# A change to a kernel

A Trainium2 kernel in Tile. Each change is traced through the code before it is run; then its result is given, and at the end why.

## The inputs

From the reference program:

~~~python
D_MODEL = 1024
BATCH = 1
SEQ = 2048
DEPTH = 1
MIX_WIDTH = D_MODEL
ATT_WIDTH = MIX_WIDTH // 2
POOL_WIDTH = MIX_WIDTH - ATT_WIDTH
HEAD_DIM = 64
N_Q_HEADS = ATT_WIDTH // HEAD_DIM
N_KV_HEADS = 2
Q_PER_KV = N_Q_HEADS // N_KV_HEADS
KV_WIDTH = N_KV_HEADS * HEAD_DIM
Q_BLOCK = 128
GRID_W = 64
AXIS_ROPE_DIM = HEAD_DIM // 2
ROPE_THETA = 10000.0
POOL_WINDOWS = (2, 4, 8, 16)
N_POOL_GROUPS = len(POOL_WINDOWS)
POOL_GROUP_DIM = POOL_WIDTH // N_POOL_GROUPS
IN_PROJ_WIDTH = ATT_WIDTH + 2 * KV_WIDTH + POOL_WIDTH
D_FF = 2816
CONV_W = 3
N_MOD = 6
EPS = 1e-6
kernel_name = "hybrid_gqa_pool_convffn_adaln_block"
_drawn_inputs = setup_inputs
def setup_inputs(seed: int = 0) -> dict:
    key = jax.random.key(seed)
    ks = jax.random.split(key, 16)
    f32 = jnp.float32
    nrm = lambda k, shape, s: jax.random.normal(k, shape, f32) * s
    return {
        "x": nrm(ks[0], (BATCH, SEQ, D_MODEL), 1.0),
        "c": nrm(ks[1], (BATCH, D_MODEL), 1.0),
        "w_ada": nrm(ks[2], (DEPTH, D_MODEL, N_MOD * D_MODEL), 0.5 * D_MODEL ** -0.5),
        "b_ada": nrm(ks[3], (DEPTH, N_MOD * D_MODEL), 0.01),
        "norm1_g": 1.0 + nrm(ks[4], (DEPTH, D_MODEL), 0.02),
        "w_in": nrm(ks[5], (DEPTH, D_MODEL, IN_PROJ_WIDTH), D_MODEL ** -0.5),
        "q_norm_g": 1.0 + nrm(ks[6], (DEPTH, HEAD_DIM), 0.02),
        "k_norm_g": 1.0 + nrm(ks[7], (DEPTH, HEAD_DIM), 0.02),
        "w_pool": nrm(ks[8], (DEPTH, N_POOL_GROUPS, POOL_GROUP_DIM, POOL_GROUP_DIM), POOL_GROUP_DIM ** -0.5),
        "pool_scale": 1.0 + nrm(ks[9], (DEPTH, POOL_WIDTH), 0.1),
        "w_out": nrm(ks[10], (DEPTH, MIX_WIDTH, D_MODEL), MIX_WIDTH ** -0.5),
        "norm2_g": 1.0 + nrm(ks[11], (DEPTH, D_MODEL), 0.02),
        "w_up": nrm(ks[12], (DEPTH, D_MODEL, 2 * D_FF), D_MODEL ** -0.5),
        "conv_w": nrm(ks[13], (DEPTH, CONV_W, 2 * D_FF), CONV_W ** -0.5),
        "conv_b": nrm(ks[14], (DEPTH, 2 * D_FF), 0.01),
        "w_down": nrm(ks[15], (DEPTH, D_FF, D_MODEL), D_FF ** -0.5),
    }
def setup_inputs(seed=0):
    import zlib
    import numpy as np
    out = dict(_drawn_inputs(seed))
    spreads = {}
    factors = {'b_ada': 5.252,
     'norm1_g': 8.0,
     'q_norm_g': 8.0,
     'k_norm_g': 8.0,
     'pool_scale': 2.97,
     'norm2_g': 8.0,
     'conv_b': 34.441}
    for name, (base, spread) in spreads.items():
        noise = np.random.default_rng([zlib.crc32(name.encode()), seed]).standard_normal(out[name].shape)
        drawn = base * np.exp(spread * noise) if base else spread * noise
        out[name] = __import__('jax').numpy.asarray(drawn.astype(out[name].dtype))
    for name, factor in factors.items():
        out[name] = (out[name] * factor).astype(out[name].dtype)
    return out
~~~

## The kernel

This version passes the check below. Parts that the changes do not touch are left out, as marked.

~~~python
from contextlib import ExitStack
import numpy as np
import concourse.bass as bass
import concourse.tile as tile
from concourse import mybir
from concourse.masks import make_identity
from concourse._compat import with_exitstack
F32 = mybir.dt.float32
F32R = mybir.dt.float32r
BF16 = mybir.dt.bfloat16
AF = mybir.ActivationFunctionType
ALU = mybir.AluOpType
AX = mybir.AxisListType
PSUM = bass.MemoryType.PSUM
P = 128
T = 2048
D = 1024
KD = D // P
NH = 8
HD = 64
NKV = 2
NG = 4
D_FF = 2816
NF = D_FF // P
EPS = 1e-6
BT = 256
NB = T // BT
QC = 512
NC = T // QC
NKT = T // P
HT = 1024
SL = 342
def step(gen, n=1):
    for _ in range(n):
        try:
            next(gen)
        except StopIteration:
            return False
    return True
def drain(gen):
    for _ in gen:
        pass
@with_exitstack
def hybrid_block(ctx: ExitStack, tc: tile.TileContext, x, c, w_ada, b_ada, norm1_g, w_in,
# ... lines 45 to 47 left out
    V, S, G, PE, SP = nc.vector, nc.scalar, nc.gpsimd, nc.tensor, nc.sync
# ... lines 49 to 54 left out
    def rows(v):
        return v.rearrange("(a p) -> a p", p=P)
# ... lines 57 to 65 left out
    const = ctx.enter_context(tc.tile_pool(name="const", bufs=1))
    ident = const.tile([P, P], F32, name="ident")
    make_identity(nc, ident)
    identr = const.tile([P, P], F32R, name="identr")
    V.tensor_copy(out=identr, in_=ident)
    ones = const.tile([P, P], F32, name="ones")
    G.memset(ones, 1.0)
    onesz = const.tile([P, 192], F32, name="onesz")
    G.memset(onesz, 0.0)
    G.memset(onesz[:, 64:128], 1.0)
    onesr = const.tile([P, 192], F32R, name="onesr")
    V.tensor_copy(out=onesr, in_=onesz)
    mhalf = const.tile([P, 16], F32, name="mhalf")
    G.memset(mhalf, -0.5)
    cols = const.tile([P, 256], F32, name="cols")
    mod_c = const.tile([P, 4, KD], F32, name="mod_c")
    CC, CB, CN1, CN2, CPS, CCB, CW = 0, 8, 56, 64, 72, 76, 128
    def wcol(tap, j):
        n = tap * 44 + j
        return cols[:, CW + n:CW + n + 1] if n < 128 else cols[:, 120 + n - 128:121 + n - 128]
    def rstd_of(pool, ss, n, inv):
        r = pool.tile([P, n], F32, tag=f"rstd{n}", name="rstd", bufs=2)
        G.tensor_scalar(out=r, in0=ss, scalar1=inv, scalar2=EPS, op0=ALU.mult, op1=ALU.add)
        G.tensor_tensor(out=r, in0=r, in1=mhalf[:, 0:n], op=ALU.pow)
        return r
    with tc.tile_pool(name="p1", bufs=1) as p1, \
            tc.tile_pool(name="ps1", bufs=1, space=PSUM) as ps1:
        rows_a = p1.tile([P, P], F32, tag="rows", name="rows_a", bufs=2)
# ... lines 94 to 102 left out
        rows_b = p1.tile([P, P], F32, tag="rows", name="rows_b", bufs=2)
        SP.dma_start(out=rows_b, in_=cw[0:128])
        tp = ps1.tile([P, 512], F32, tag="tp", name="tpc", bufs=2)
        PE.transpose(out=tp[:, 0:128], in_=rows_a, identity=ident)
        PE.transpose(out=tp[:, 128:256], in_=rows_b, identity=ident)
        V.tensor_copy(out=cols, in_=tp[:, 0:256])
        cact = const.tile([P, KD], F32, name="cact")
        S.activation(out=cact, in_=cols[:, CC:CC + 8], func=AF.Silu)
        g10 = p1.tile([P, 10, HD], F32, name="g10")
        qkrow = p1.tile([P, P], F32, tag="rows", name="qkrow", bufs=2)[0:1, :]
        SP.dma_start(out=qkrow[:, 0:64], in_=q_norm_g.unsqueeze(0))
        SP.dma_start(out=qkrow[:, 64:128], in_=k_norm_g.unsqueeze(0))
        gq = ps1.tile([P, 512], F32, tag="tp", name="gq", bufs=2)
        PE.matmul(gq[:, 0:128], ones[0:1, :], qkrow, start=True, stop=True)
        for h in range(10):
            V.tensor_copy(out=g10[:, h], in_=gq[:, 0:64] if h < 8 else gq[:, 64:128])
        def big(tag):
            t = p1.tile([P, KD, BT], F32R, tag=tag, name=f"big_{tag}", bufs=2).bitcast(F32)
            t = t.rearrange("p k t -> p (k t)")
            return [t[:, 0:D], t[:, D:2 * D]]
        def small(tag, shape, dtype=F32R, bufs=1):
            t = p1.tile(shape, dtype, tag=tag, name=f"small_{tag}", bufs=bufs)
            if dtype is F32R:
                t = t.bitcast(F32)
            if len(shape) == 3:
                t = t.rearrange("p a b -> p (a b)")
            elif len(shape) == 4:
                t = t.rearrange("p a b c -> p (a b c)")
            return t[:, 0:D]
        def gen_acc(sec, acc, stage, ahead=2):
            was = []
            def load(k):
                if k < KD:
                    was.append(stage())
                    SP.dma_start(out=was[k], in_=w_ada[k * P:(k + 1) * P, sec * D:(sec + 1) * D])
# ... lines 138 to 140 left out
            for k in range(KD):
                wa = was[k]
                if k == 0:
                    V.tensor_scalar(out=acc, in0=wa, scalar1=cact[:, 0:1], scalar2=None, op0=ALU.mult)
                else:
                    V.scalar_tensor_tensor(out=acc, in0=wa, scalar=cact[:, k:k + 1], in1=acc,
                                           op0=ALU.mult, op1=ALU.add)
                load(k + ahead)
                yield
        def mod_col(sec, slot, acc):
            ps = ps1.tile([P, 512], F32, tag="pu", name=f"mc{sec}", bufs=2)
            for j in range(KD):
                PE.matmul(ps[:, j:j + 1], acc[:, j * P:(j + 1) * P], ones[:, 0:1], start=True, stop=True)
            V.tensor_tensor(out=mod_c[:, slot], in0=ps[:, 0:KD],
                            in1=cols[:, CB + 8 * sec:CB + 8 * sec + 8], op=ALU.add)
        def mod_scale(slot, cn):
            V.scalar_tensor_tensor(out=mod_c[:, slot], in0=mod_c[:, slot], scalar=1.0,
                                   in1=cols[:, cn:cn + 8], op0=ALU.add, op1=ALU.mult)
        def new_acc(sec):
            return p1.tile([P, D], F32, tag="macc", name=f"macc{sec}", bufs=1)
        def stage():
            return p1.tile([P, D], F32, tag="stage", name="stage", bufs=2)
        def gen_col(sec, slot, cn=None):
            acc = new_acc(sec)
            yield from gen_acc(sec, acc, stage)
            for _ in range(4):
                yield
            mod_col(sec, slot, acc)
            if cn is not None:
                mod_scale(slot, cn)
            yield
        def gen_row(sec, slot):
# ... lines 173 to 178 left out
            for n in range(2):
                ps = ps1.tile([P, 512], F32, tag="pu", name=f"mr{sec}_{n}", bufs=2)
                PE.matmul(ps, ones, acc[:, n * 512:(n + 1) * 512], start=True, stop=False)
                PE.matmul(ps, ones[0:1, :], brow[0:1, n * 512:(n + 1) * 512], start=False, stop=True)
                V.tensor_copy(out=acc[:, n * 512:(n + 1) * 512], in_=ps)
                yield
            if slot == 1:
                SP.dma_start(out=g_scr, in_=acc)
                return
            wss = {}
            ks = (4, 5, 6, 7, 0, 1, 2, 3)
            for i, k in enumerate(ks):
                for k_ in ks[i:i + 2]:
                    if k_ not in wss:
                        wss[k_] = stage()
                        SP.dma_start(out=wss[k_], in_=w_out[k_ * P:(k_ + 1) * P])
                yield
                ws = wss[k]
                V.tensor_tensor(out=ws, in0=ws, in1=acc, op=ALU.mult)
                wh = p1.tile([P, D], F32R, tag="woh", name=f"woh{k}", bufs=1)
                S.copy(out=wh, in_=ws)
                V.tensor_tensor(out=ws, in0=ws, in1=wh.bitcast(F32), op=ALU.subtract)
                SP.dma_start(out=wo_scr[0, k * P:(k + 1) * P], in_=wh.bitcast(F32))
                SP.dma_start(out=wo_scr[1, k * P:(k + 1) * P], in_=ws)
                yield
        hts = {}
        def gen_h(b):
            xns = []
            for t in range(2):
                tok = b * BT + t * P
                xt = p1.tile([P, D], F32, tag="xt", name=f"xt{tok}", bufs=3)
                SP.dma_start(out=xt, in_=x[tok:tok + P])
                junk = p1.tile([P, D], BF16, tag="junk", name=f"junk{tok}", bufs=1)
                ss = p1.tile([P, 1], F32, tag="ss", name=f"ss{tok}", bufs=2)
                S.activation(out=junk, in_=xt, func=AF.Square, accum_out=ss)
                r = rstd_of(p1, ss, 1, 1.0 / D)
                V.tensor_scalar(out=xt, in0=xt, scalar1=r, scalar2=None, op0=ALU.mult)
                xns.append(xt)
            yield
            h_hi = p1.tile([P, KD, BT], F32R, tag="h_hi", name=f"h_hi{b}", bufs=2)
            h_lo = p1.tile([P, KD, BT], F32R, tag="h_lo", name=f"h_lo{b}", bufs=2)
            hts[b] = (h_hi, h_lo)
            for kp in range(KD // 2):
                tp = ps1.tile([P, 2, BT], F32, tag="tp", name=f"tp{b}_{kp}", bufs=2)
                hf = p1.tile([P, 2, BT], F32, tag="hf", name=f"hf{b}_{kp}", bufs=2)
                for i in range(2):
                    k = 2 * kp + i
                    for t in range(2):
                        PE.transpose(out=tp[:, i, t * P:(t + 1) * P], in_=xns[t][:, k * P:(k + 1) * P],
                                     identity=ident)
                        yield
                for i in range(2):
                    k = 2 * kp + i
                    S.activation(out=hf[:, i], in_=tp[:, i], func=AF.Identity,
                                 scale=mod_c[:, 0, k:k + 1], bias=mod_c[:, 1, k:k + 1])
                S.copy(out=h_hi[:, 2 * kp:2 * kp + 2], in_=hf)
                V.tensor_tensor(out=h_lo[:, 2 * kp:2 * kp + 2], in0=hf,
                                in1=h_hi[:, 2 * kp:2 * kp + 2].bitcast(F32), op=ALU.subtract)
        h0 = gen_h(0)
        bufs_a = [stage(), stage()] + big("h_hi") + big("h_lo") + big("h_hi") + big("h_lo")
        acc_sc = small("woh", [P, D])
        acc_sh = new_acc(0)
        it = [0]
        def stage_a():
            it[0] += 1
            return bufs_a[(it[0] - 1) % len(bufs_a)]
        drain(gen_acc(1, acc_sc, stage_a, 8))
        step(h0)
        mod_col(1, 0, acc_sc)
        mod_scale(0, CN1)
        drain(gen_acc(0, acc_sh, stage_a, 8))
        mod_col(0, 1, acc_sh)
        wi_hi = p1.tile([P, KD, 1280], F32R, name="wi_hi")
        wi_lo = p1.tile([P, KD, 1280], F32R, name="wi_lo")
        bufs_w = [stage(), stage(), small("qst", [P, NH, P], F32), small("qhl", [P, NH, 2, HD]),
                  small("mst0", [P, NG, 264]), small("mst1", [P, NG, 264])]
        for n, c0 in enumerate((768, 896, 1024, 1152, 0, 128, 256, 384, 512, 640)):
            ws = bufs_w[n % len(bufs_w)].rearrange("p (k f) -> p k f", k=KD)
            cs = slice(c0, c0 + P)
            SP.dma_start(out=ws, in_=w_in[:, cs].rearrange("(k p) f -> p k f", p=P))
            S.copy(out=wi_hi[:, :, cs], in_=ws)
            V.tensor_tensor(out=wi_lo[:, :, cs], in0=ws, in1=wi_hi[:, :, cs].bitcast(F32), op=ALU.subtract)
            if n == 1:
                drain(h0)
        wp_hi = p1.tile([P, NG, P], F32R, name="wp_hi")
        wp_lo = p1.tile([P, NG, P], F32R, name="wp_lo")
        wps = stage()[:, 0:NG * P].rearrange("p (g d) -> p g d", g=NG)
        SP.dma_start(out=wps, in_=w_pool.rearrange("g c d -> c g d"))
        S.copy(out=wp_hi, in_=wps)
        V.tensor_tensor(out=wp_lo, in0=wps, in1=wp_hi.bitcast(F32), op=ALU.subtract)
        edge = p1.tile([P, NG, 16], F32, name="edge")
        for g in range(NG):
            w = 2 << g
            for i in range(8):
                lo_cnt = min(i + w // 2, w)
                G.memset(edge[:, g, i:i + 1], 1.0 / lo_cnt)
                t_ = T - 8 + i
                hi_cnt = min(w, T - t_ + w // 2)
                G.memset(edge[:, g, 8 + i:9 + i], 1.0 / hi_cnt)
        UW = BT + 24
        prev_u = [None] * NG
        def gen_u(b, us):
            h_hi, h_lo = hts[b]
            last = b == NB - 1
            for g in range(NG):
                u = p1.tile([P, UW], F32, tag=f"u{g}", name=f"u{b}_{g}", bufs=2 + g // 2)
                if b == 0:
                    G.memset(u[:, 0:16], 0.0)
                else:
                    G.tensor_copy(out=u[:, 0:16], in_=prev_u[g][:, BT:BT + 16])
                if last:
                    G.memset(u[:, BT + 16:BT + 24], 0.0)
                ps = ps1.tile([P, 512], F32, tag="pu", name=f"pu{b}_{g}", bufs=2)
                n = 0
                cs = slice(768 + g * P, 768 + (g + 1) * P)
                for k in range(KD):
                    for w_, h_ in ((wi_hi, h_hi), (wi_hi, h_lo), (wi_lo, h_hi)):
                        PE.matmul(ps[:, 0:BT], w_[:, k, cs], h_[:, k], start=n == 0, stop=n == 23)
                        n += 1
                        yield
                S.copy(out=u[:, 16:16 + BT], in_=ps[:, 0:BT])
                prev_u[g] = u
                us.append(u)
        def gen_qkv(b, t, chains):
            h_hi, h_lo = hts[b]
            ts_ = slice(t * P, (t + 1) * P)
            tok = b * BT + t * P
            pa = ps1.tile([P, 512], F32, tag="pq", name=f"pa{tok}", bufs=3)
            pb = ps1.tile([P, 512], F32, tag="pq", name=f"pb{tok}", bufs=3)
            n = 0
            for k in range(KD):
                for h_, w_ in ((h_hi, wi_hi), (h_hi, wi_lo), (h_lo, wi_hi)):
                    PE.matmul(pa[:, 0:384], h_[:, k, ts_], w_[:, k, 0:384], start=n == 0, stop=n == 23)
                    PE.matmul(pb[:, 0:384], h_[:, k, ts_], w_[:, k, 384:768], start=n == 0, stop=n == 23)
                    n += 1
                    yield
            raw = p1.tile([P, 10, HD], F32, tag="raw", name=f"raw{tok}", bufs=2)
            rf = raw.rearrange("p h d -> p (h d)")
            S.copy(out=rf[:, 0:384], in_=pa[:, 0:384])
            S.copy(out=rf[:, 384:640], in_=pb[:, 0:256])
            vst = p1.tile([P, NKV, P], F32R, tag="vst", name=f"vst{tok}", bufs=2)
            for a in range(NKV):
                pv = pb[:, 256 + 64 * a:320 + 64 * a]
                vh = vst[:, a, 64 - 64 * a:128 - 64 * a]
                S.copy(out=vh, in_=pv)
                V.tensor_tensor(out=vst[:, a, 64 * a:64 * a + 64], in0=pv, in1=vh.bitcast(F32),
                                op=ALU.subtract)
            SP.dma_start(out=v_scr[tok:tok + P], in_=vst.bitcast(F32))
            cs_t = p1.tile([P, 2, HD], F32, tag="rope", name=f"rope{tok}", bufs=2)
            SP.dma_start(out=cs_t, in_=rope[tok:tok + P])
            chains.append((b, tok, raw, cs_t))
        def gen_rope(b, tok, raw, cs_t, res):
            E = V if b == NB - 1 else G
            t1 = p1.tile([P, 10, HD], F32, tag="t1", name=f"t1{tok}", bufs=1)
            S.activation(out=t1, in_=raw, func=AF.Square)
            V.tensor_tensor(out=raw, in0=raw, in1=g10, op=ALU.mult)
            yield
            ss = p1.tile([P, 10], F32, tag="ss10", name=f"ss10{tok}", bufs=2)
            V.tensor_reduce(out=ss, in_=t1, axis=AX.X, op=ALU.add)
            r = rstd_of(p1, ss, 10, 1.0 / HD)
            yield
            yield
            V.tensor_tensor(out=raw, in0=raw, in1=r.unsqueeze(2).broadcast_to([P, 10, HD]), op=ALU.mult)
            yield
            sn = cs_t[:, 1].rearrange("p (x y i) -> p x y i", x=2, y=2)
            for y in range(2):
                for ax in range(2):
                    o_ = t1.rearrange("p h (x y i) -> p h x y i", x=2, y=2)[:, :, ax, y]
                    i_ = raw.rearrange("p h (x y i) -> p h x y i", x=2, y=2)[:, :, ax, 1 - y]
                    E.tensor_tensor(out=o_, in0=i_, in1=sn[:, ax, y].unsqueeze(1).broadcast_to([P, 10, 16]),
                                    op=ALU.mult)
            E.tensor_tensor(out=raw, in0=raw, in1=cs_t[:, 0].unsqueeze(1).broadcast_to([P, 10, HD]),
                            op=ALU.mult)
            yield
            yield
            V.tensor_tensor(out=raw, in0=raw, in1=t1, op=ALU.add)
            khl = p1.tile([P, NKV, 4, HD], F32R, tag="khl", name=f"khl{tok}", bufs=1)
            for i in range(2):
                S.copy(out=khl[:, :, i], in_=raw[:, 8:10])
            V.tensor_tensor(out=khl[:, :, 2], in0=raw[:, 8:10], in1=khl[:, :, 0].bitcast(F32),
                            op=ALU.subtract)
            S.copy(out=khl[:, :, 3], in_=ones.rearrange("p (a d) -> p a d", a=2))
            yield
            qhl = p1.tile([P, NH, 2, HD], F32R, tag="qhl", name=f"qhl{tok}", bufs=1)
            S.copy(out=qhl[:, :, 0], in_=raw[:, 0:8])
            V.tensor_tensor(out=qhl[:, :, 1], in0=raw[:, 0:8], in1=qhl[:, :, 0].bitcast(F32),
                            op=ALU.subtract)
            res.append((tok, qhl, khl))
            yield
        def gen_tr(tok, qhl, khl):
            for _ in range(4):
                yield
            tr = ps1.tile([P, 4, P], F32R, tag="tr", name=f"trk{tok}", bufs=1)
            for a in range(NKV):
                for i in range(2):
                    PE.transpose(out=tr[:, 2 * i + a],
                                 in_=khl[:, a, 2 * i:2 * i + 2].rearrange("p a d -> p (a d)"),
                                 identity=identr)
                    yield
            kst = p1.tile([P, 2 * NKV, P], F32, tag="kst", name=f"kst{tok}", bufs=1)
            S.copy(out=kst, in_=tr.bitcast(F32))
            SP.dma_start(out=k_scr[:, :, :, tok:tok + P].rearrange("i a p t -> p (i a) t"), in_=kst)
            qst = p1.tile([P, NH, P], F32, tag="qst", name=f"qst{tok}", bufs=1)
            for hb in range(2):
                tr = ps1.tile([P, 4, P], F32R, tag="tr", name=f"tr{tok}_{hb}", bufs=1)
                for h in range(4):
                    PE.transpose(out=tr[:, h], in_=qhl[:, hb * 4 + h].rearrange("p a d -> p (a d)"),
                                 identity=identr)
                    yield
                S.copy(out=qst[:, hb * 4:hb * 4 + 4], in_=tr.bitcast(F32))
            SP.dma_start(out=q_scr[:, :, tok:tok + P].rearrange("h p t -> p h t"), in_=qst)
        def windows(b, us):
            last = b == NB - 1
            nout = BT + (8 if last else 0)
            L = 16 + BT + (8 if last else 0)
            res = []
            for g in range(NG):
                u = us[g]
                w = 2 << g
                src, n = u, L
                for lev in range(g + 1):
                    sh = 1 << lev
                    dst = p1.tile([P, UW], F32, tag=f"win{lev % 2}", name=f"win{b}_{g}_{lev}", bufs=1)
                    E = V if last else G
                    E.tensor_tensor(out=dst[:, 0:n - sh], in0=src[:, 0:n - sh], in1=src[:, sh:n], op=ALU.add)
                    src, n = dst, n - sh
                off = 8 - w // 2
                pf = p1.tile([P, 264], F32, tag="pf", name=f"pf{b}_{g}", bufs=1)
                V.scalar_tensor_tensor(out=pf[:, 0:nout], in0=src[:, off:off + nout], scalar=1.0 / w,
                                       in1=u[:, 8:8 + nout], op0=ALU.mult, op1=ALU.subtract)
                fix = []
                if b == 0:
                    fix.append((8, 0))
                if last:
                    fix.append((256, 8))
                for i0, e0 in fix:
                    V.tensor_tensor(out=pf[:, i0:i0 + 8], in0=src[:, off + i0:off + i0 + 8],
                                    in1=edge[:, g, e0:e0 + 8], op=ALU.mult)
                    V.tensor_tensor(out=pf[:, i0:i0 + 8], in0=pf[:, i0:i0 + 8],
                                    in1=u[:, 8 + i0:16 + i0], op=ALU.subtract)
                ph = p1.tile([P, 264], F32R, tag="ph", name=f"ph{b}_{g}", bufs=2)
                pl = p1.tile([P, 264], F32R, tag="pl", name=f"pl{b}_{g}", bufs=2)
                S.copy(out=ph[:, 0:nout], in_=pf[:, 0:nout])
                V.tensor_tensor(out=pl[:, 0:nout], in0=pf[:, 0:nout], in1=ph[:, 0:nout].bitcast(F32),
                                op=ALU.subtract)
                res.append((ph, pl))
                yield res
        def gen_mix(b, us):
            nout = BT + (8 if b == NB - 1 else 0)
            t0 = b * BT
            mst = [p1.tile([P, NG, 264], F32R, tag=f"mst{i}", name=f"mst{b}_{i}", bufs=1) for i in range(2)]
            wg = windows(b, us)
            res = next(wg)
            for _ in range(3):
                yield
            for g in range(NG):
                if g + 1 < NG:
                    next(wg)
                ph, pl = res[g]
                for _ in range(3):
                    yield
                ps = ps1.tile([P, 512], F32, tag="pu", name=f"pm{b}_{g}", bufs=2)
                for n, (w_, h_) in enumerate(((wp_hi, ph), (wp_hi, pl), (wp_lo, ph))):
                    PE.matmul(ps[:, 0:nout], w_[:, g], h_[:, 0:nout], start=n == 0, stop=n == 2)
                    yield
                sc = cols[:, CPS + g:CPS + g + 1]
                S.mul(out=mst[0][:, g, 0:nout], in_=ps[:, 0:nout], mul=sc)
                V.scalar_tensor_tensor(out=mst[1][:, g, 0:nout], in0=ps[:, 0:nout], scalar=sc,
                                       in1=mst[0][:, g, 0:nout].bitcast(F32), op0=ALU.mult, op1=ALU.subtract)
            i0 = 8 if b == 0 else 0
            for i in range(2):
                SP.dma_start(out=mix_scr[i, :, :, t0 - 8 + i0:t0 - 8 + nout].rearrange("g p t -> p g t"),
                             in_=mst[i][:, :, i0:nout].bitcast(F32))
        def chain(*gens):
            for g in gens:
                yield from g
        late = chain(gen_row(2, 0), gen_col(3, 2), gen_col(4, 3, CN2), gen_row(5, 1))
        idle = iter(())
        trs = []
        ropes = []
        mix = idle
        for b in range(NB):
            us, chains = [], []
            last = b == NB - 1
            nxt = gen_h(b + 1) if not last else idle
            parts = [gen_u(b, us), gen_qkv(b, 0, chains), gen_qkv(b, 1, chains)]
            if last:
                parts = parts[1:] + parts[:1]
            w0 = 0 if last else 96
            rope_g = ropes.pop(0) if ropes else idle
            tr_g = idle
            n = 0
            for _ in chain(*parts):
                n += 1
                if n == 2:
                    step(nxt)
                if chains:
                    ropes.append(gen_rope(*chains.pop(), trs))
                slow = w0 <= n < w0 + 48
                if n % (4 if slow else 9) == 0 and not step(rope_g) and ropes:
                    rope_g = ropes.pop(0)
                    step(rope_g)
                if n % (2 if slow else 4) == 0 and not step(tr_g) and trs:
                    tr_g = gen_tr(*trs.pop(0))
                    step(tr_g)
                if not last and n >= 64 and n % 3 == 0:
                    step(nxt)
                if n >= 12 and n % (2 if slow else 4) == 1:
                    step(mix)
                if n % 8 == 6:
                    step(late)
            drain(nxt)
            drain(mix)
            drain(rope_g)
            while chains:
                ropes.append(gen_rope(*chains.pop(), trs))
            if last:
                while ropes or trs:
                    if trs:
                        drain(gen_tr(*trs.pop(0)))
                    if ropes:
                        drain(ropes.pop(0))
            drain(tr_g)
            mix = gen_mix(b, us)
            hts.pop(b)
        drain(late)
        drain(mix)
    ctx3 = ctx.enter_context(ExitStack())
    with tc.tile_pool(name="po", bufs=1, side="right", reuse_waits="tile") as po, \
            tc.tile_pool(name="ps2", bufs=1, space=PSUM, reuse_waits="tile") as ps2:
        ctx2 = ExitStack()
        px = ctx2.enter_context(tc.tile_pool(name="px", bufs=1, side="right", reuse_waits="tile"))
        p2 = ctx2.enter_context(tc.tile_pool(name="p2", bufs=1, reuse_waits="tile"))
        kA = p2.tile([P, NKV, T], F32R, name="kA")
        kB = p2.tile([P, NKV, T], F32R, name="kB")
        vt = p2.tile([P, NKT, 5 * HD], F32R, name="vt")
        wo_hi = po.tile([P, KD, D], F32R, name="wo_hi")
        wo_lo = po.tile([P, KD, D], F32R, name="wo_lo")
        def load_kv(a):
            for t0, t1 in ((0, T - BT), (T - BT, T)):
                for i, m in enumerate((kA, kB)):
                    G.dma_start(out=m[:, a, t0:t1], in_=k_scr[i, a, :, t0:t1])
            G.dma_start(out=vt[:, :, 192 * a:192 * a + P], in_=v_scr[:, a].rearrange("(n p) d -> p n d", p=P))
        def load_wo(k):
            for i, m in enumerate((wo_hi, wo_lo)):
                G.dma_start(out=m[:, k:k + 4],
                            in_=wo_scr[i, k * P:(k + 4) * P].rearrange("(k p) n -> p k n", p=P))
        V.tensor_copy(out=vt[:, :, 128:192], in_=ones[:, 0:64].unsqueeze(1).broadcast_to([P, NKT, 64]))
        units = [(c_, h) for c_ in range(NC) for h in range(NH)]
        NU = len(units)
        qtiles = {}
        def load_q(u):
            if u >= NU:
                return
            c_, h = units[u]
            qa = p2.tile([P, QC], F32R, tag="qa", name=f"qa{u}", bufs=3)
            qb = p2.tile([P, QC], F32R, tag="qb", name=f"qb{u}", bufs=3)
            cs = slice(c_ * QC, (c_ + 1) * QC)
            G.dma_start(out=qa, in_=q_scr[h, :, cs])
            G.dma_start(out=qb[0:64], in_=q_scr[h, 0:64, cs])
            qtiles[u] = (qa, qb)
        def gen_max(u):
            c_, h = units[u]
            a = h // 4
            qa, qb = qtiles[u]
            mx = p2.tile([P, 4, 4], F32, tag="mx", name=f"mx{u}", bufs=2)
            for qt in range(4):
                for j in range(4):
                    ps = ps2.tile([P, 512], F32, tag="mx", name=f"pmx{u}_{qt}_{j}", bufs=2)
                    PE.matmul(ps, qa[:, qt * P:(qt + 1) * P], kA[:, a, j * 512:(j + 1) * 512],
                              start=True, stop=True)
                    V.tensor_reduce(out=mx[:, qt, j:j + 1], in_=ps, axis=AX.X, op=ALU.max)
                    yield
            nm = p2.tile([P, 4], F32R, tag="nm", name=f"nm{u}", bufs=2)
            V.tensor_reduce(out=nm, in_=mx, axis=AX.X, op=ALU.max, negate=True)
            row = ps2.tile([P, 512], F32, tag="mx", name=f"row{u}", bufs=2)
            yield
            for qt in range(4):
                PE.matmul(row[0:1, qt * P:(qt + 1) * P], nm[:, qt:qt + 1], identr, start=True, stop=True)
            S.copy(out=qb[64:65, :], in_=row[0:1, :])
            yield
        att = {}
        open_units = {}
        ONE_PE = 2
        def gen_unit(u):
            c_, h = units[u]
            a = h // 4
            qa, qb = qtiles.pop(u)
            acc = p2.tile([P, QC], F32, tag="acc", name=f"acc{u}", bufs=1)
            A = ps2.tile([P, 512], F32, tag="A", name=f"A{u}", bufs=1)
            B = ps2.tile([P, 512], F32, tag="B", name=f"B{u}", bufs=1)
            o64 = slice(64 * a, 64 * a + P)
            pend = []
            first = []
            def pv(kt, ph, pl):
                PE.matmul(A, vt[:, kt, 192 * a:192 * a + P], ph, start=kt == 0, stop=kt == NKT - 1)
                PE.matmul(B, vt[:, kt, 64 + 64 * a:192 + 64 * a], pl, start=kt == 0, stop=False)
                if kt >= NKT - ONE_PE:
                    PE.matmul(B, onesr[:, o64], ph, start=False, stop=False)
            for kt in range(NKT):
                ks = slice(kt * P, (kt + 1) * P)
                s = ps2.tile([P, 512], F32, tag="S", name=f"S{u}_{kt}", bufs=3)
                PE.matmul(s, kA[:, a, ks], qa, start=True, stop=False)
                PE.matmul(s, kB[0:65, a, ks], qb[0:65], start=False, stop=True)
                ph = p2.tile([P, QC], F32R, tag="ph", name=f"ph{u}_{kt}", bufs=3)
                pl = p2.tile([P, QC], F32R, tag="pl", name=f"pl{u}_{kt}", bufs=3)
# ... lines 585 to 587 left out
                if kt == 1:
                    G.tensor_tensor(out=acc, in0=first[0].bitcast(F32), in1=ph.bitcast(F32), op=ALU.add)
                elif 1 < kt < NKT - ONE_PE:
                    G.tensor_tensor(out=acc, in0=acc, in1=ph.bitcast(F32), op=ALU.add)
                first.append(ph)
                pend.append((kt, ph, pl))
# ... lines 594 to 603 left out
            o1 = p2.tile([P, QC], F32, tag="o1", name=f"o1{u}", bufs=2)
            rb = p2.tile([P, QC], F32, tag="rb", name=f"rb{u}", bufs=1)
            rc = p2.tile([P, 4], F32, tag="rc", name=f"rc{u}", bufs=2)
            S.copy(out=o1[dr], in_=A[rr])
            S.copy(out=o1[r0:r0 + 1], in_=B[r0:r0 + 1])
            V.tensor_tensor(out=o1[dr], in0=A[dr], in1=o1[dr], op=ALU.add)
            V.tensor_tensor(out=o1[dr], in0=B[dr], in1=o1[dr], op=ALU.add)
            SP.dma_start(out=r_scr[u, 0], in_=o1[r0:r0 + 1])
            SP.dma_start(out=rc, in_=r_scr[u, 0].rearrange("o (p i) -> (o p) i", i=4))
# ... lines 613 to 617 left out
        def finish(u):
            c_, h = units[u]
            o1, rb, dr = open_units.pop(u)
            if h == 0:
                pool = po if c_ % 2 else px
                att[c_] = pool.tile([P, 4, QC], F32R, tag="atth", name=f"atth{c_}", bufs=1), \
                    pool.tile([P, 4, QC], F32R, tag="attl", name=f"attl{c_}", bufs=1)
            if h % 2 == 0:
                att["f"] = px.tile([P, QC], F32, tag="att", name=f"att{u}", bufs=1)
# ... lines 627 to 634 left out
        def gen_out(c_, half, wait=0):
            cs = slice(c_ * QC, (c_ + 1) * QC)
            if half == 1:
                src = []
                for i in range(2):
                    m = px.tile([P, NG, QC], F32R, tag=f"mix{i}", name=f"mix{i}_{c_}", bufs=1)
                    G.dma_start(out=m, in_=mix_scr[i, :, :, cs].rearrange("g p t -> p g t"))
                    src.append(m)
                for _ in range(wait):
                    yield
            else:
                for _ in range(wait):
                    yield
                src = att.pop(c_)
            sh, sl = src
            for t in range(4):
                tok = c_ * QC + t * P
                ts_ = slice(t * P, (t + 1) * P)
                for n in range(2):
                    ns = slice(n * 512, (n + 1) * 512)
                    x1 = po.tile([P, 512], F32, tag="x1", name=f"x1{tok}_{n}_{half}", bufs=2)
                    SP.dma_start(out=x1, in_=x[tok:tok + P, ns] if half == 1 else x1_scr[tok:tok + P, ns])
                    ps = ps2.tile([P, 512], F32, tag="misc", name=f"po{tok}_{n}_{half}", bufs=1)
                    i = 0
                    for k in range(4):
                        for l_, r_ in ((sh, wo_hi), (sh, wo_lo), (sl, wo_hi)):
                            PE.matmul(ps, l_[:, k, ts_], r_[:, 4 * half + k, ns], start=i == 0, stop=i == 11)
                            i += 1
                            yield
                    V.tensor_tensor(out=x1, in0=ps, in1=x1, op=ALU.add)
                    SP.dma_start(out=x1_scr[tok:tok + P, ns], in_=x1)
        def gen_ln2(t, x1, xn, hf, ptag, stat):
            tok = t * P
            SP.dma_start(out=x1, in_=x1_scr[tok:tok + P])
            ss = stat.tile([P, 1], F32, tag="ss2", name=f"ss2{tok}", bufs=2)
# ... lines 670 to 675 left out
            for q in range(2):
                tp = ps2.tile([P, 4, P], F32, tag=ptag, name=f"tp2{tok}_{q}", bufs=1 if ptag == "misc" else 3)
# ... lines 678 to 684 left out
        def ln2_early(t):
            xt = px.tile([P, NG, QC], F32R, tag="mix0", name=f"lx{t}", bufs=1)
            ht = px.tile([P, NG, QC], F32R, tag="mix1", name=f"lh{t}", bufs=1)
            xt = xt.bitcast(F32).rearrange("p g t -> p (g t)")
            ht = ht.bitcast(F32).rearrange("p g t -> p (g t)")
            yield from gen_ln2(t, xt[:, 0:D], xt[:, D:2 * D], ht[:, 0:D], "misc", p2)
# ... lines 691 to 706 left out
        for u in range(NU):
            nxt = gen_max(u + 1) if u + 1 < NU else iter(())
            if u % NH == 0:
                drain(filler)
# ... lines 711 to 714 left out
            for _ in gen_unit(u):
# ... lines 716 to 723 left out
                if n == 2:
                    load_q(u + 3) if u > 0 else None
            drain(nxt)
            if u == 0:
# ... lines 728 to 731 left out
        pa = ctx3.enter_context(tc.tile_pool(name="pa", bufs=1, reuse_waits="tile"))
        PARTS = ((0, 768, 386), (768, 768, 386), (1536, 512, 258))
        OPS = ("b11", "t2", "b21", "t3", "t1", "t4", "b22")
        def raw4(name):
            return pa.tile([P, D], F32, tag="raw4", name=name, bufs=3)
        def raw2(name):
            return pa.tile([P, 512], F32, tag="raw2", name=name, bufs=3)
        def gen_ops(p, res):
            o0, no, N = PARTS[p]
            t = {}
            for nm in OPS:
                t[nm] = tuple(pa.tile([P, 4, 386], F32R, tag=f"{nm}{i}", name=f"{nm}{i}_{p}", bufs=1)
# ... lines 744 to 748 left out
            for k in range(4):
# ... lines 750 to 762 left out
                b11, b12, b21, b22 = hb[0][:, 0:N], hb[0][:, N:2 * N], hb[1][:, 0:N], hb[1][:, N:2 * N]
                def split(nm, src, eng):
                    h_, l_ = t[nm][0][:, k, 0:N], t[nm][1][:, k, 0:N]
                    if eng is S:
                        S.copy(out=h_, in_=src)
                    else:
                        V.tensor_copy(out=h_, in_=src)
                    V.tensor_tensor(out=l_, in0=src, in1=h_.bitcast(F32), op=ALU.subtract)
                split("b11", b11, S)
                t1 = raw2(f"t1_{p}_{k}")[:, 0:N]
# ... lines 773 to 796 left out
    with tc.tile_pool(name="p3", bufs=1, reuse_waits="tile") as p3, \
            tc.tile_pool(name="ps3", bufs=1, space=PSUM, reuse_waits="tile") as ps3:
        SEQ = ("a11", "s2", "a12", "s3", "s1", "a22", "s4")
        def gen_w(p, j, res):
# ... lines 801 to 810 left out
            def split(nm, src):
                h_ = p3.tile([P, 4, P], F32R, tag="whi", name=f"wh_{nm}{p}_{j}", bufs=7)
                l_ = p3.tile([P, 4, P], F32R, tag="wlo", name=f"wl_{nm}{p}_{j}", bufs=7)
                hf, lf = h_.rearrange("p k f -> p (k f)"), l_.rearrange("p k f -> p (k f)")
                S.copy(out=hf, in_=src)
                eng = V if p == 2 and nm in ("s3", "s4") else G
                eng.tensor_tensor(out=lf, in0=src, in1=hf.bitcast(F32), op=ALU.subtract)
                w[nm] = (h_, l_)
            split("a11", a11)
            yield
            s1, s2 = raw2(f"s1_{p}_{j}"), raw2(f"s2_{p}_{j}")
            G.tensor_tensor(out=s1, in0=a21, in1=a22, op=ALU.add)
            G.tensor_tensor(out=s2, in0=s1, in1=a11, op=ALU.subtract)
            split("s2", s2)
# ... lines 825 to 839 left out
        def gen_wd(p, j, res):
            ws = p3.tile([P, D], F32, tag="wds", name=f"wds{p}_{j}", bufs=1)
# ... lines 842 to 844 left out
            for n in range(2):
                src = ws[:, n * 512:(n + 1) * 512]
                h_ = p3.tile([P, 512], F32R, tag="wdh", name=f"wdh{p}_{j}_{n}", bufs=3)
                l_ = p3.tile([P, 512], F32R, tag="wdl", name=f"wdl{p}_{j}_{n}", bufs=3)
                S.copy(out=h_, in_=src)
                eng = V if p == 2 else G
                eng.tensor_tensor(out=l_, in0=src, in1=h_.bitcast(F32), op=ALU.subtract)
                r.append((h_, l_))
                yield
            res[(p, j)] = r
        def gen_up(p, j, wres, gres):
# ... lines 856 to 858 left out
            ug = p3.tile([P, 772], F32, tag="ug", name=f"ug{p}_{j}", bufs=1)
            uv = p3.tile([P, 772], F32, tag="uv", name=f"uv{p}_{j}", bufs=1)
            p1s = p3.tile([P, 386], F32, tag="p1s", name=f"p1s{p}_{j}", bufs=1)[:, 0:N]
            w1 = p3.tile([P, 386], F32, tag="w1", name=f"w1{p}_{j}", bufs=1)[:, 0:N]
            w7 = p3.tile([P, 386], F32, tag="w7", name=f"w7{p}_{j}", bufs=1)[:, 0:N]
            def bank(nm):
                return ps3.tile([P, 512], F32, tag="pp", name=f"pp{nm}{p}_{j}", bufs=5)[:, 0:N]
            def prod(ps, a, b):
                (ah, al), (bh, bl) = w[a], o[b]
                i = 0
                for k in range(4):
                    for l_, r_ in ((ah, bh), (ah, bl), (al, bh)):
                        PE.matmul(ps, l_[:, k], r_[:, k, 0:N], start=i == 0, stop=i == 11)
                        i += 1
                        yield
# ... lines 874 to 877 left out
            yield from prod(b2, "s2", "t2")
            V.tensor_tensor(out=w1, in0=b2, in1=p1s, op=ALU.add)
            b1 = bank("2")
            yield from prod(b1, "a12", "b21")
            V.tensor_tensor(out=ug[:, 0:N], in0=b1, in1=p1s, op=ALU.add)
            b3 = bank("7")
            yield from prod(b3, "s3", "t3")
            V.tensor_tensor(out=w7, in0=b3, in1=w1, op=ALU.add)
            b4 = bank("5")
            yield from prod(b4, "s1", "t1")
            V.tensor_tensor(out=uv[:, N:2 * N], in0=b4, in1=w7, op=ALU.add)
            V.tensor_tensor(out=w1, in0=b4, in1=w1, op=ALU.add)
            b5 = bank("4")
            yield from prod(b5, "a22", "t4")
            V.tensor_tensor(out=uv[:, 0:N], in0=w7, in1=b5, op=ALU.subtract)
            b4 = bank("3")
            yield from prod(b4, "s4", "b22")
            V.tensor_tensor(out=ug[:, N:2 * N], in0=b4, in1=w1, op=ALU.add)
            ac = []
            for gv, u in ((1, uv), (0, ug)):
                fj = gv * NF + j
                t_ = p3.tile([P, 768], F32, tag=f"ac{gv}", name=f"ac{gv}{p}_{j}", bufs=1)[:, 0:no]
                S.activation(out=t_, in_=u[:, 1:1 + no], func=AF.Identity,
                             scale=wcol(1, fj), bias=cols[:, CCB + fj:CCB + fj + 1])
                V.scalar_tensor_tensor(out=t_, in0=u[:, 0:no], scalar=wcol(0, fj), in1=t_,
                                       op0=ALU.mult, op1=ALU.add)
                V.scalar_tensor_tensor(out=t_, in0=u[:, 2:2 + no], scalar=wcol(2, fj), in1=t_,
                                       op0=ALU.mult, op1=ALU.add)
                ac.append(t_)
            av, ag = ac
            S.activation(out=ag, in_=ag, func=AF.Silu)
            V.tensor_tensor(out=ag, in0=ag, in1=av, op=ALU.mult)
            gh = p3.tile([P, 768], F32R, tag="gh", name=f"gh{p}_{j}", bufs=2)[:, 0:no]
            gl = p3.tile([P, 768], F32R, tag="gl", name=f"gl{p}_{j}", bufs=2)[:, 0:no]
# ... lines 912 to 914 left out
        def gen_down(p, j, ys, gres, dres):
# ... lines 916 to 918 left out
            for n in range(2):
                ns = slice(n * 512, (n + 1) * 512)
                dh, dl = wd[n]
                for t in range(no // P):
                    ts_ = slice(t * P, (t + 1) * P)
                    ps = ps3.tile([P, 512], F32, tag="py", name=f"py{p}_{j}_{t}_{n}", bufs=3)
                    for i, (l_, r_) in enumerate(((gh, dh), (gh, dl), (gl, dh))):
                        PE.matmul(ps, l_[:, ts_], r_, start=i == 0, stop=i == 2)
                    if j == 0:
                        S.copy(out=ys[t][:, ns], in_=ps)
                    else:
                        V.tensor_tensor(out=ys[t][:, ns], in0=ps, in1=ys[t][:, ns], op=ALU.add)
                    yield
        def finish_part(p, ys):
            o0, no, N = PARTS[p]
            gb = p3.tile([P, D], F32, tag="wds", name=f"gb{p}", bufs=1)
            SP.dma_start(out=gb, in_=g_scr)
            for t in range(no // P):
                tok = o0 + t * P
                xr = raw4(f"xr{p}_{t}")
                SP.dma_start(out=xr, in_=x1_scr[tok:tok + P])
                V.tensor_tensor(out=ys[t], in0=ys[t], in1=gb, op=ALU.mult)
                G.tensor_tensor(out=ys[t], in0=ys[t], in1=xr, op=ALU.add)
                SP.dma_start(out=out[tok:tok + P], in_=ys[t])
        wres, dres, gres = {}, {}, {}
# ... lines 944 to 948 left out
        for idx, (p, j) in enumerate(seq):
            if j == 0:
                pys = ys
                ys = [p3.tile([P, D], F32, tag=f"y{t}", name=f"y{p}_{t}", bufs=1)
                      for t in range(PARTS[p][1] // P)] if p == 0 else None
            nxt = gen_w(*seq[idx + 1], wres) if idx + 1 < len(seq) else iter(())
            wdg = gen_wd(p, j, dres)
            ngrp = 2 * PARTS[p][1] // P
# ... lines 957 to 970 left out
            if j == 0 and p > 0:
                finish_part(p - 1, pys)
                ys = [p3.tile([P, D], F32, tag=f"y{t}", name=f"y{p}_{t}", bufs=1)
# ... lines 974 to 979 left out
_INS = ["x", "c", "w_ada", "b_ada", "norm1_g", "w_in", "q_norm_g", "k_norm_g", "w_pool", "pool_scale",
        "w_out", "norm2_g", "w_up", "conv_w", "conv_b", "w_down"]
def _rope_table():
    f32 = np.float32
    row = np.repeat(np.arange(T // 64), 64).astype(f32)
    col = np.tile(np.arange(64), T // 64).astype(f32)
# ... lines 986 to 996 left out
def kernel(**inputs):
# ... lines 998 to 1001 left out
    for name in _INS:
        a = np.ascontiguousarray(inputs[name])
        arrays[f"in_{name}_dram"] = a
        args.append(nc.dram_tensor(f"in_{name}_dram", a.shape, mybir.dt.from_np(a.dtype),
# ... lines 1006 to 1008 left out
    args.append(nc.dram_tensor("in_rope_dram", tab.shape, F32, kind="ExternalInput").ap())
    args.append(nc.dram_tensor("out_0_dram", (1, T, D), F32, kind="ExternalOutput").ap())
# ... lines 1011 to 1015 left out
~~~

## The check

Each version is built for the chip and then run in the instruction-level simulator with its race detector on. The run must end, and the outputs must be finite and agree with the reference within bounds. A version can fail by a data race, a semaphore race, a deadlock, NaN or inf, wrong values, a read of memory that it has not written, or a refusal by the build. The simulator fills memory that was never written with NaN and refuses most reads of bytes that still belong to an earlier tile. Tile gives a tile its slot at its first write; tiles of one tag take their slots in the order in which the code first writes them, while other ready work may be reordered; a deadlock over slots is found when the kernel is built.

## Change 1, to the kernel above

~~~diff
--- before.py
+++ after.py
@@ -351,6 +351,7 @@
                             op=ALU.mult)
             yield
             yield
+            yield
             V.tensor_tensor(out=raw, in0=raw, in1=t1, op=ALU.add)
             khl = p1.tile([P, NKV, 4, HD], F32R, tag="khl", name=f"khl{tok}", bufs=1)
             for i in range(2):
@@ -366,7 +367,7 @@
             res.append((tok, qhl, khl))
             yield
         def gen_tr(tok, qhl, khl):
-            for _ in range(4):
+            for _ in range(6):
                 yield
             tr = ps1.tile([P, 4, P], F32R, tag="tr", name=f"trk{tok}", bufs=1)
             for a in range(NKV):
@@ -399,8 +400,7 @@
                 for lev in range(g + 1):
                     sh = 1 << lev
                     dst = p1.tile([P, UW], F32, tag=f"win{lev % 2}", name=f"win{b}_{g}_{lev}", bufs=1)
-                    E = V if last else G
-                    E.tensor_tensor(out=dst[:, 0:n - sh], in0=src[:, 0:n - sh], in1=src[:, sh:n], op=ALU.add)
+                    V.tensor_tensor(out=dst[:, 0:n - sh], in0=src[:, 0:n - sh], in1=src[:, sh:n], op=ALU.add)
                     src, n = dst, n - sh
                 off = 8 - w // 2
                 pf = p1.tile([P, 264], F32, tag="pf", name=f"pf{b}_{g}", bufs=1)
~~~

### Trace

1. The diff, in order.
   - Hunk 1: `gen_rope` gets one more `yield` before `V.tensor_tensor(out=raw, in0=raw, in1=t1...)`. This delays emission of the writes of `khl` and `qhl` (both `bufs=1`) by one step.
   - Hunk 2: `gen_tr` waits 6 steps instead of 4 before its first transpose. This touches PSUM tag `tr` (`bufs=1`) and tags `kst` and `qst` (`bufs=1`).
   - Hunk 3: the adds in `windows` run on V for every b. This touches tags `win0`, `win1` and the reads of `u`.

2. Hunk 3: is the new V operand legal? `dst` and `src` are F32 SBUF tiles at partition 0, so both inputs start in one quadrant, and block 7 already took this form. The shifted read `src[:, sh:n]` goes to a different tile from `dst`. The last input columns are covered: u is written at 0:16 and 16:272, with 272:280 set when `last`, and L is 272 or 280. Between GpSimd and V, Tile sets the semaphores. This closes.

3. Step counts for the two generators.
   - `gen_rope` had 8 yields and has 9: `khl` is written in step 8, `qhl` and `res.append` come in step 9, and the end is step 10.
   - `gen_tr` had 16 yields and has 18: khl transposes in steps 7-10, the `kst` copy and first q transpose in step 11, q transposes in 11-18, the end in 19.
   - Each block has 96 + 24 + 24 = 144 yields.

4. Middle block (b = 1..6). `gen_tr(b-1, 0)` starts at n=4: khl reads at 28-40, q reads at 44-72. `gen_rope(b-1, 1)` writes khl at 72 and qhl at 81, after those reads. `gen_tr(b-1, 1)` starts at 84, is slow from 96, and has khl reads at 102-108 and q reads at 110-124. `gen_rope(b, 0)` starts at 124 and writes khl and qhl only in the end drain. In these blocks every old read is emitted before the new write.

5. Block 7, first part (w0=0, slow for n < 48). `gen_tr(6, 0)` steps at n=2m: khl 14-20, q 22-36. `gen_rope(6, 1)` steps at 4m: khl at 32, qhl at 36, one transpose before the old tile's last read. Is that a cycle? The last transpose goes into `tr..._1`, first written at n=30, so it already holds its slot and needs nothing from the new qhl. PE can issue it; no cycle here.

6. Block 7, continued. `gen_tr(6, 1)` starts at 38, reaches step 6 at 48, reads khl at 52-64 and q at 68-96, and ends at 100. `gen_rope(7, 0)` starts at 40; 44 is step 2, then 54, 63, 72, 81, 90, with khl at 99 and qhl at 108. `gen_tr(7, 0)` starts at 108 and steps every 4: step 10 falls on n=144. The loop therefore stops after the fourth khl transpose, with no `kst` copy and no q transpose emitted. `gen_rope(7, 1)` starts at 117 and reaches step 4 at 144.

7. What follows the loop? `drain(rope_g)` emits the khl and qhl writes of (7,1) and appends it to `trs`. Then `drain(gen_tr(*trs.pop(0)))` emits all of `gen_tr(7, 1)`, and only afterwards does `drain(tr_g)` emit the rest of `gen_tr(7, 0)`. The first writes of tag `kst` thus come in the order (7,1), (7,0), while those of `trk` come as (7,0), (7,1).

8. Can that order be served with one slot each? `trk(7,1)` needs the slot of `trk(7,0)`, freed by `S.copy(out=kst, in_=tr.bitcast(F32))` of (7,0). That copy is the first write of `kst(7,0)`, which comes after `kst(7,1)` in its tag. `kst(7,1)` is copied from `trk(7,1)`, so the chain closes on itself. A second ring exists: `qhl(7,1)` needs the q reads of (7,0), which need `tr(7,0)_0`, queued behind `tr(7,1)_0`, which reads `qhl(7,1)`.

9. Check with the old counts: `gen_rope(7, 0)` appended at n=90, `gen_tr(7, 0)` started at 92 and reached step 14 at 144. By then `kst`, `qst` and both q `tr` tiles had been first written, and only two transposes remained. Those could go ahead under slots already held, so the old order had no ring.

10. Lines inside `gen_row` and `gen_acc` are left out; they do not use `tr`, `kst` or `qhl` in what is printed, and the ring does not pass through them. Reordering of ready work does not help, since nothing in the ring is ready. The forecast is a slot deadlock at the tail of block 7, found when the kernel is built, on every schedule.

Verdict before the run: it deadlocks (chance of passing: 4 in 100).

### Result

The version deadlocked.

~~~text
DeadlockException: Deadlock detected!
Tile qhl1920_4048 (needed by I-4049, InstTensorCopy from kernel.py::364) is waiting for a slot of tag 'qhl' of pool 'p1' (bufs=1); all of that tag's slots are held by qhl1792_3978.
Tile trk1920_4051 (needed by I-4052, InstMatmult from kernel.py::375) is waiting for a slot of tag 'tr' of pool 'ps1' (bufs=1); all of that tag's slots are held by trk1792_4018.
If the tiles on a line above must be live at the same time, raise bufs= for their tag or give some of them another tag.
  line 1011, in kernel: with tile.TileContext(nc) as tc:
~~~

## Trying a fix

Steps 7 and 8 found it: tokens 1792 and 1920 are (7,0) and (7,1), so `qhl1920` waiting on `qhl1792` and `trk1920` on `trk1792` are its two rings. The repair must emit the rest of `gen_tr(7, 0)` before anything more of (7,1).

~~~diff
--- before.py
+++ after.py
@@ -490,4 +490,5 @@
             drain(nxt)
             drain(mix)
+            drain(tr_g)
             drain(rope_g)
             while chains:
@@ -499,5 +500,4 @@
                     if ropes:
                         drain(ropes.pop(0))
-            drain(tr_g)
             mix = gen_mix(b, us)
             hts.pop(b)
~~~

With `drain(tr_g)` ahead of `drain(rope_g)`, the `kst`, `qst` and `tr` tiles of 1792 all come before those of 1920, and its last `qhl` read precedes the new `qhl` write. Middle blocks have finished `tr_g` by then, so their order stays. No tile or space is added. At n=36 of block 7 `qhl` is still written one transpose early, which step 5 shows to be no ring. The remaining risk is a fault hidden in later phases, which the change does not touch. Chance of passing: 92 in 100.

The patched version passed the check.

The run confirms that the patched version passes with all three hunks kept; it was not run on a chip. The patch cures the fault, for the check that stops the build. "must emit the rest of `gen_tr(7, 0)` before anything more of (7,1)" asks more than the tag-order rule does: by that rule the rest need only precede `gen_tr(7, 1)`, an order that was not run. No part of the change is given up; only the code order at the tail of block 7 differs.

## Why change 1 failed

Tiles of one tag are first written in code order, so with `bufs=1` a slot must become free without any work of the tile behind it. That rule comes from the check's text; the `kst` link is read from the code. Before the change, the shorter counts protected the tail: the first writes of 1792 in `kst`, `qst` and `tr` were all emitted before the closing drains.

On a chip. The build stops while the instructions are being ordered, so no program exists and nothing reaches a chip.

The trace in hindsight. The forecast was right, and steps 6 to 8 decided it: the counts to n = 144, the emission order at the tail, and the ring over `tr`, `qhl` and `kst`.

The counts that hold on recounting are 9 and 18 yields, 144 per block, the append at 108 and step 10 at 144; with the old counts, append at 90, start at 92 and step 14 at 144.

The failing run shows the `qhl` and `tr` waits of step 8, which are one link of each ring and not the whole rings. It prints neither the `kst` link nor the place of `tr(7,0)_0` behind `tr(7,1)_0`; both rest on the tag-order rule. The patched version keeps the longer waits and moves only a drain, so the emission order, and not the counts alone, made the deadlock. It also keeps the adds of `windows` on V, which agrees with step 2 for the check. Step 10 set aside left-out lines, and the ring does not need them.

To carry over. When the steps of interleaved generators change and their tiles share tags with few slots, recount each block to its final step and list the first writes of each tag in the order in which the closing drains emit them. A half-finished generator drained after its successor can close a ring over slots.
